# A change to a kernel

A Trainium2 kernel in Tile for eight cores. Each change is traced through the code before it is run; then its result is given, and at the end why.

## The inputs

From the reference program:

~~~python
D_MODEL = 1024
BATCH = 1
SEQ = 512
DEPTH = 1
HEAD_DIM = 64
MOBA_HEADS = 8
NSA_HEADS = 8
NSA_GROUPS = 2
NSA_HPG = NSA_HEADS // NSA_GROUPS
N_HEADS_TOTAL = MOBA_HEADS + NSA_HEADS
MOBA_WIDTH = MOBA_HEADS * HEAD_DIM
NSA_WIDTH = NSA_HEADS * HEAD_DIM
NSA_KV_WIDTH = NSA_GROUPS * HEAD_DIM
MOBA_BLOCK = 256
MOBA_TOPK = 3
CMP_LEN = 32
CMP_STRIDE = 16
CMP_HIDDEN = 256
SEL_BLOCK = 64
SEL_TOPN = 16
WINDOW = 512
NUM_BUCKETS = 32
MAX_DISTANCE = 1024
Q_CHUNK = 64
EPS = 1e-6
NEG = -1e30
BIG = 1e30
SPLIT_SIZES = (MOBA_WIDTH, MOBA_WIDTH, MOBA_WIDTH, MOBA_WIDTH, NSA_WIDTH, NSA_KV_WIDTH, NSA_KV_WIDTH, NSA_KV_WIDTH, NSA_KV_WIDTH, NSA_KV_WIDTH, NSA_KV_WIDTH, 3 * NSA_HEADS, NSA_WIDTH, 2 * D_MODEL)
IN_WIDTH = sum(SPLIT_SIZES)
kernel_name = 'hybrid_moba_nsa_gated_block'
_drawn_inputs = setup_float32
def setup_float32(seed: int = 0) -> dict:
    key = jax.random.key(0)
    ks = jax.random.split(key, 19)
    def normal(k, shape, s):
        return jax.random.normal(k, shape, jnp.float32) * s
    def gain(k, shape):
        return 1.0 + 0.1 * jax.random.normal(k, shape, jnp.float32)
    L = DEPTH
    flat = CMP_LEN * HEAD_DIM
    return {
        'x': normal(ks[0], (BATCH, SEQ, D_MODEL), 1.0),
        'norm_w': gain(ks[1], (L, D_MODEL)),
        'w_in': normal(ks[2], (L, D_MODEL, IN_WIDTH), D_MODEL ** -0.5),
        'q_norm_a': gain(ks[3], (L, HEAD_DIM)),
        'k_norm_a': gain(ks[4], (L, HEAD_DIM)),
        'q_norm_b': gain(ks[5], (L, HEAD_DIM)),
        'k_norm_cmp': gain(ks[6], (L, HEAD_DIM)),
        'k_norm_sel': gain(ks[7], (L, HEAD_DIM)),
        'k_norm_win': gain(ks[8], (L, HEAD_DIM)),
        'cmp_pos_k': normal(ks[9], (L, CMP_LEN, HEAD_DIM), 0.1),
        'cmp_w1_k': normal(ks[10], (L, flat, CMP_HIDDEN), flat ** -0.5),
        'cmp_w2_k': normal(ks[11], (L, CMP_HIDDEN, HEAD_DIM), CMP_HIDDEN ** -0.5),
        'cmp_pos_v': normal(ks[12], (L, CMP_LEN, HEAD_DIM), 0.1),
        'cmp_w1_v': normal(ks[13], (L, flat, CMP_HIDDEN), flat ** -0.5),
        'cmp_w2_v': normal(ks[14], (L, CMP_HIDDEN, HEAD_DIM), CMP_HIDDEN ** -0.5),
        'rel_bias': normal(ks[15], (NUM_BUCKETS, N_HEADS_TOTAL), 0.5),
        'w_branch_a': normal(ks[16], (L, MOBA_WIDTH, D_MODEL), MOBA_WIDTH ** -0.5),
        'w_branch_b': normal(ks[17], (L, NSA_WIDTH, D_MODEL), NSA_WIDTH ** -0.5),
        'w_out': normal(ks[18], (L, D_MODEL, D_MODEL), D_MODEL ** -0.5),
    }
def setup_float32(seed=0):
    import zlib
    import numpy as np
    out = dict(_drawn_inputs(seed))
    spreads = {}
    factors = {'norm_w': 3.103,
     'q_norm_a': 8.0,
     'k_norm_a': 8.0,
     'q_norm_b': 8.0,
     'k_norm_cmp': 8.0,
     'k_norm_sel': 8.0,
     'k_norm_win': 8.0,
     'cmp_pos_k': 8.0,
     'cmp_pos_v': 7.002}
    for name, (base, spread) in spreads.items():
        noise = np.random.default_rng([zlib.crc32(name.encode()), seed]).standard_normal(out[name].shape)
        drawn = base * np.exp(spread * noise) if base else spread * noise
        out[name] = jnp.asarray(drawn.astype(out[name].dtype))
    for name, factor in factors.items():
        out[name] = (out[name] * factor).astype(out[name].dtype)
    return out
def setup_inputs():
    return {k: jnp.asarray(v).astype(jnp.bfloat16) for k, v in setup_float32(0).items()}
~~~

## The kernel

This version passes the check below. Lines that stand in the diff are not repeated here, as marked.

~~~python
import math
import numpy as np
import concourse.bass as bass
from concourse import mybir
from concourse.masks import make_identity
BF = mybir.dt.bfloat16
F16 = mybir.dt.float16
F32 = mybir.dt.float32
ALU = mybir.AluOpType
ACTF = mybir.ActivationFunctionType
AX = mybir.AxisListType
GROUPS = [list(range(8))]
EPS = 1e-6
NEG = -1e30
def input_shard_spec():
    return {}
def _bucket(dist):
    nf = np.maximum(dist, 16).astype(np.float32)
    large = 16 + (np.log(nf / np.float32(16)) / np.float32(math.log(64)) * np.float32(16)).astype(np.int32)
    return np.where(dist < 16, dist, np.minimum(large, 31))
def _bf16(a):
    import ml_dtypes
    return np.ascontiguousarray(a.astype(ml_dtypes.bfloat16))
# ... lines 24 to 43 stand in the diff
        tc.sbuf_pool(name="wts", bufs=1) as wp,
        tc.sbuf_pool(name="act", bufs=1) as ap_,
        tc.sbuf_pool(name="work", bufs=3) as wk,
        tc.psum_pool(name="mm", bufs=4) as pm,
# ... lines 48 to 142 stand in the diff
            S.activation(out=sqj[:], in_=xt[:, i], func=ACTF.Square, accum_out=ss[:])
            rs = wk.tile([128, 1], F32, name="rs")
            rsqrt_mean(rs[:], ss[:], 1, 1.0 / 1024, "rst")
            xn = wk.tile([128, 1024], F16, name="xn")
            V.tensor_scalar(xn[:], xt[:, i], rs[:], None, ALU.mult)
# ... lines 148 to 303 stand in the diff
                    T.transpose(pps[:, j], pr[:, 128 * j : 128 * j + 128], idb[:])
# ... lines 305 to 342 stand in the diff
        pc = wk.tile([128, 4, 31], BF, name="pc")
# ... lines 344 to 350 stand in the diff
            T.transpose(pcps[0:31, i], pc[:, i], idb[:])
        pcT = wk.tile([32, 4, 128], BF, name="pcT")
        V.tensor_copy(pcT[0:31], pcps[0:31])
        for i in range(4):
            T.matmul(oc_ps[:, i], lhsT=pcT[0:31, i], rhs=vcmp[0:31], start=True, stop=True)
# ... lines 356 to 386 stand in the diff
                T.matmul(
                    fps[64 * h : 64 * h + 64],
                    lhsT=mT[:, r],
                    rhs=wout[:, r, 512 * h : 512 * h + 512],
                    start=r == 0,
                    stop=r == 7,
                )
        res = ap_.tile([128, 512], BF, name="res")
        V.tensor_tensor(out=res[:], in0=fps[:], in1=xs[:], op=ALU.add)
        fin = ap_.tile([128, 8, 512], BF, name="fin")
        with tc.collective(replica_groups=GROUPS, shared_outs=[fin[:]], sems=1) as cc:
            (recv,) = cc.sems
            inc = cc.remote_dma_broadcast_einops(fin[:], res[:], remote_sem=recv, repeat="R p f -> S p R f")
            cc.wait_inc(recv, inc, acquire=[fin[:]])
        for h in range(2):
            nc.sync.dma_start(
                out=out[0].rearrange("(r t) (h c) -> h t r c", t=64, h=2)[h], in_=fin[64 * h : 64 * h + 64]
            )
~~~

## The check

Each version is built for the chip and then run in the instruction-level simulator with its race detector on. The run must end, and the outputs must be finite and agree with the reference within bounds. A version can fail by a data race, a semaphore race, a deadlock, NaN or inf, wrong values, a read of memory that it has not written, or a refusal by the build. The simulator fills memory that was never written with NaN and refuses most reads of bytes that still belong to an earlier tile. Tile gives a tile its slot at its first write; tiles of one tag take their slots in the order in which the code first writes them, while other ready work may be reordered; a deadlock over slots is found when the kernel is built. The race detector takes semaphore waits and drains, with what follows from them, as order. Queue order serves between TensorE's matmuls and transposes, except in the row-tile case below; on another engine it does not order a compute instruction's write after an earlier compute instruction's read, whatever the distance. It also counts as data races, when nothing orders them, two engines on one PSUM bank and 32-partition quadrant, reads included; two matmuls from different row tiles of one tiling mode into one bank and quadrant; and two Pool instructions in which different Q7 cores both read or both write the same 16 partitions, the cores being counted from each operand's start partition. A wait on an engine's compute instruction covers its earlier compute instructions. Most reads of SBUF or PSUM bytes last written under another tensor's name are refused, padding included.

## Change 1, to the kernel above

~~~diff
--- before.py
+++ after.py
@@ -24,20 +24,21 @@
 def kernel(tc, ins, outs):
     nc = tc.nc
     out = outs[0]
-    pid = nc.sync.partition_id()
-    grp = pid // 4
+    V, S, P, T = nc.vector, nc.scalar, nc.gpsimd, nc.tensor
     x = ins["x"]
     w_in = ins["w_in"]
+    pid = nc.sync.partition_id()
+    pid_p = nc.gpsimd.partition_id()
+    pid_v = nc.vector.partition_id()
     onehot = np.zeros((32, 512), np.float32)
-    dist = 511 - np.arange(512)
-    onehot[_bucket(dist), np.arange(512)] = 1.0
+    onehot[_bucket(511 - np.arange(512)), np.arange(512)] = 1.0
     onehot_d = nc.inline_tensor(_bf16(onehot), name="onehot")
-    flip_d = nc.inline_tensor(_bf16(np.eye(128, dtype=np.float32)[::-1]), name="flip")
     t = np.arange(512)
-    cm = np.where((np.arange(31) * 16 + 31)[None] <= t[:, None], 0.0, NEG).astype(np.float32)
-    cmask_d = nc.inline_tensor(np.ascontiguousarray(cm.reshape(4, 128, 31).transpose(1, 0, 2)), name="cmask")
-    rowv = (t >= 31).astype(np.float32).reshape(4, 128).T
-    rowv_d = nc.inline_tensor(np.ascontiguousarray(rowv), name="rowvalid")
+    cst = np.zeros((128, 128), np.float32)
+    cmn = np.where((np.arange(31) * 16 + 31)[None] <= t[:, None], 0.0, NEG).astype(np.float32)
+    cst[:, 0:124] = cmn.reshape(4, 128, 31).transpose(1, 0, 2).reshape(128, 124)
+    cst[:, 124:128] = (t >= 31).astype(np.float32).reshape(4, 128).T
+    cst_d = nc.inline_tensor(cst, name="cst")
     bias_dram = nc.dram_tensor("bias_scratch", [2, 640], BF)
     with (
         tc.sbuf_pool(name="const", bufs=1) as cp,
@@ -48,95 +49,88 @@
         tc.psum_pool(name="tp", bufs=2) as pt,
         tc.psum_pool(name="pv", bufs=2) as pv,
     ):
-        V, S, P, T = nc.vector, nc.scalar, nc.gpsimd, nc.tensor
         xt = ap_.tile([128, 4, 1024], BF, name="xt")
         xr = x[0].rearrange("(k p) c -> p k c", p=128)
-        nw = cp.tile([128, 8], BF, name="nw")
-        w1s = wp.tile([128, 8, 5, 64], BF, name="w1s")
-        wkv = wp.tile([128, 8, 6, 64], BF, name="wkv")
-        wzg = wp.tile([128, 8, 67], BF, name="wzg")
-        wgm = wp.tile([128, 8, 2, 128], BF, name="wgm")
         wi = w_in[0].rearrange("(k p) c -> p k c", p=128)
-        nc.sync.dma_start(out=xt[:, 0], in_=xr[:, 0])
-        nc.sync.dma_start(out=nw[:], in_=ins["norm_w"][0].rearrange("(k p) -> p k", p=128))
-        for s, c0 in enumerate((0, 512, 1024, 1536, 2048)):
-            nc.sync.dma_start(out=w1s[:, :, s], in_=wi[:, :, bass.ds(pid * 64 + c0, 64)])
-        for k in range(1, 4):
-            nc.sync.dma_start(out=xt[:, k], in_=xr[:, k])
-        for s in range(6):
-            nc.sync.dma_start(out=wkv[:, :, s], in_=wi[:, :, bass.ds(grp * 64 + (2560 + 128 * s), 64)])
-        nc.sync.dma_start(out=wzg[:, :, 0:64], in_=wi[:, :, bass.ds(pid * 64 + 3352, 64)])
-        nc.sync.dma_start(out=wzg[:, :, 64:67], in_=wi[:, :, bass.ds(pid * 3 + 3328, 3)])
-        for a in range(2):
-            nc.sync.dma_start(out=wgm[:, :, a], in_=wi[:, :, bass.ds(pid * 128 + (3864 + 1024 * a), 128)])
-        gains = cp.tile([128, 6], BF, name="gains")
-        for h in range(2):
-            for j, nme in enumerate(("q_norm_a", "k_norm_a", "q_norm_b", "k_norm_sel", "k_norm_win", "k_norm_cmp")):
-                S.dma_start(out=gains[64 * h : 64 * h + 64, j : j + 1], in_=ins[nme][0, :, None])
+        wkv = wp.tile([128, 8, 128], BF, name="wkv")
+        wown = wp.tile([128, 8, 387], BF, name="wown")
+        wgm = wp.tile([128, 8, 256], BF, name="wgm")
+        for k in range(4):
+            S.dma_start(out=xt[:, k], in_=xr[:, k])
+        nc.sync.dma_start(out=wkv[:], in_=wi[:, :, bass.ds(pid * 128 + 2560, 128)])
+        for s, c0 in enumerate((0, 2048, 512, 1024, 1536, 3352)):
+            nc.sync.dma_start(out=wown[:, :, 64 * s : 64 * s + 64], in_=wi[:, :, bass.ds(pid * 64 + c0, 64)])
+        nc.sync.dma_start(out=wown[:, :, 384:387], in_=wi[:, :, bass.ds(pid * 3 + 3328, 3)])
+        par = cp.tile([22, 128], BF, name="par")
+        P.dma_start(out=par[0:8], in_=ins["norm_w"][0].rearrange("(k p) -> k p", p=128))
+        for j, nme in enumerate(("q_norm_a", "k_norm_a", "q_norm_b", "k_norm_sel", "k_norm_win", "k_norm_cmp")):
+            P.dma_start(
+                out=par[8 + j : 9 + j, :].rearrange("o (h d) -> o h d", h=2),
+                in_=ins[nme][:, None, :].broadcast_to([1, 2, 64]),
+            )
         relb = cp.tile([32, 2], BF, name="relb")
         rb = ins["rel_bias"].rearrange("b (s h) -> b s h", s=2)
-        nc.sync.dma_start(out=relb[:], in_=rb[:, :, bass.ds(pid, 1)].rearrange("b s h -> b (s h)"))
+        P.dma_start(out=relb[:], in_=rb[:, :, bass.ds(pid_p, 1)].rearrange("b s h -> b (s h)"))
         oh = cp.tile([32, 512], BF, name="oh")
-        S.dma_start(out=oh[:], in_=onehot_d[:, :])
-        cmask = cp.tile([128, 4, 31], F32, name="cmask")
-        S.dma_start(out=cmask[:], in_=cmask_d[:, :, :])
-        rowvt = cp.tile([128, 4], F32, name="rowvt")
-        S.dma_start(out=rowvt[:], in_=rowv_d[:, :])
-        post = cp.tile([32, 128], BF, name="post")
-        S.dma_start(out=post[:, 0:64], in_=ins["cmp_pos_k"][0])
-        S.dma_start(out=post[:, 64:128], in_=ins["cmp_pos_v"][0])
-        w1c = wp.tile([128, 32, 256], BF, name="w1c")
-        nc.sync.dma_start(out=w1c[0:64], in_=ins["cmp_w1_k"][0].rearrange("(l d) h -> d l h", d=64))
-        nc.sync.dma_start(out=w1c[64:128], in_=ins["cmp_w1_v"][0].rearrange("(l d) h -> d l h", d=64))
+        P.dma_start(out=oh[:], in_=onehot_d[:, :])
+        cstt = cp.tile([128, 128], F32, name="cstt")
+        P.dma_start(out=cstt[:], in_=cst_d[:, :])
+        lj_p = pid_p % 4
+        for b, nme in enumerate(("cmp_pos_k", "cmp_pos_v")):
+            P.dma_start(out=par[14:22, 64 * b : 64 * b + 64], in_=ins[nme][0, bass.ds(lj_p * 8, 8), :])
+        cmask = cstt[:, 0:124].rearrange("p (a b) -> p a b", a=4)
+        rowvt = cstt[:, 124:128]
+        nc.sync.dma_start(out=wgm[:], in_=wi[:, :, bass.ds(pid * 256 + 3864, 256)])
+        w1c = wp.tile([128, 8, 256], BF, name="w1c")
         w2c = wp.tile([128, 2, 2, 64], BF, name="w2c")
+        lj = pid % 4
+        for b, nme in enumerate(("cmp_w1_k", "cmp_w1_v")):
+            nc.sync.dma_start(
+                out=w1c[64 * b : 64 * b + 64],
+                in_=ins[nme][0, bass.ds(lj * 512, 512), :].rearrange("(l d) h -> d l h", d=64),
+            )
         nc.sync.dma_start(out=w2c[:, 0], in_=ins["cmp_w2_k"][0].rearrange("(a p) d -> p a d", p=128))
         nc.sync.dma_start(out=w2c[:, 1], in_=ins["cmp_w2_v"][0].rearrange("(a p) d -> p a d", p=128))
-        wab = wp.tile([128, 8, 1024], BF, name="wab")
-        nc.sync.dma_start(out=wab[0:64], in_=ins["w_branch_a"][0].rearrange("(r d) n -> d r n", d=64))
-        nc.sync.dma_start(out=wab[64:128], in_=ins["w_branch_b"][0].rearrange("(r d) n -> d r n", d=64))
-        wout = wp.tile([128, 8, 1024], BF, name="wout")
-        nc.sync.dma_start(out=wout[:], in_=ins["w_out"][0].rearrange("(r p) n -> p r n", p=128))
-        xs = wp.tile([128, 512], BF, name="xs")
-        for h in range(2):
-            nc.sync.dma_start(out=xs[64 * h : 64 * h + 64, :], in_=x[0, bass.ds(pid * 64, 64), 512 * h : 512 * h + 512])
         idf = cp.tile([128, 128], F16, name="idf")
         make_identity(nc, idf[:])
         idb = cp.tile([128, 128], BF, name="idb")
         V.tensor_copy(idb[:], idf[:])
         flip = cp.tile([128, 128], BF, name="flip")
-        S.dma_start(out=flip[:], in_=flip_d[:, :])
+        P.memset(flip[:], 0.0)
+        P.affine_select(
+            out=flip[:], in_=flip[:], compare_op=ALU.not_equal, fill=1.0, base=-127, pattern=[[1, 128]], channel_multiplier=1
+        )
         mhalf = cp.tile([128, 8], F32, name="mhalf")
         V.memset(mhalf[:], -0.5)
-        g32 = cp.tile([128, 6], F32, name="g32")
-        V.tensor_copy(g32[:], gains[:])
-        V.tensor_scalar(g32[:, 0:1], g32[:, 0:1], 0.125, None, ALU.mult)
-        V.tensor_scalar(g32[:, 2:3], g32[:, 2:3], 0.125, None, ALU.mult)
-        nw32 = cp.tile([128, 8], F32, name="nw32")
-        V.tensor_copy(nw32[:], nw[:])
+        parps = pt.tile([128, 22], BF, name="tp")
+        T.transpose(parps[:], par[:], idb[0:22, 0:22])
+        part = cp.tile([128, 22], F32, name="part")
+        V.tensor_copy(part[:], parps[:])
+        nw32 = part[:, 0:8]
+        posT = part[:, 14:22]
+        gk = cp.tile([128, 4], F32, name="gk")
+        for j, (q, k) in enumerate(((8, 9), (10, 11), (10, 12), (10, 13))):
+            V.scalar_tensor_tensor(gk[:, j : j + 1], part[:, q : q + 1], 0.125, part[:, k : k + 1], ALU.mult, ALU.mult)
         bps = pm.tile([2, 512], F32, name="mm")
         T.matmul(bps[:], lhsT=relb[:], rhs=oh[:], start=True, stop=True)
         bsb = cp.tile([2, 640], BF, name="bsb")
         V.memset(bsb[:, 512:640], NEG)
         V.tensor_copy(bsb[:, 0:512], bps[:])
-        nc.sync.dma_start(out=bias_dram[:, :], in_=bsb[:])
+        P.dma_start(out=bias_dram[:, :], in_=bsb[:])
         ub = cp.tile([128, 2, 512], BF, name="ub")
         ubr = cp.tile([128, 2, 512], BF, name="ubr")
         for h in range(2):
-            src = bass.AP(bias_dram, 640 * h, [[1, 128], [1, 512]])
-            nc.sync.dma_start(out=ubr[:, h], in_=src)
+            P.dma_start(out=ubr[:, h], in_=bass.AP(bias_dram, 640 * h, [[1, 128], [1, 512]]))
             ups = pm.tile([128, 512], F32, name="mm")
             T.matmul(ups[:], lhsT=flip[:], rhs=ubr[:, h], start=True, stop=True)
             V.tensor_copy(ub[:, h], ups[:])
-        posps = pt.tile([128, 128], BF, name="tp")
-        T.transpose(posps[:, 0:32], post[:], idb[0:32, 0:32])
-        posT = cp.tile([128, 32], BF, name="posT")
-        V.tensor_copy(posT[:], posps[:, 0:32])
         def rsqrt_mean(dst, ss, n, scale, tmp_name):
             tmp = wk.tile([128, 8], F32, name=tmp_name)
             p = ss.shape[0]
             V.tensor_scalar(tmp[0:p, 0:n], ss, scale, EPS, ALU.mult, ALU.add)
             P.tensor_tensor(out=dst, in0=tmp[0:p, 0:n], in1=mhalf[0:p, 0:n], op=ALU.pow)
         hT = ap_.tile([128, 8, 512], F16, name="hT")
+        kvps = pv.tile([128, 4, 2, 64], F32, name="pv")
         for i in range(4):
             sqj = wk.tile([128, 1024], BF, name="sqj")
             ss = wk.tile([128, 1], F32, name="ss")
@@ -148,156 +142,88 @@
             hps = pt.tile([128, 8, 128], F16, name="tp")
             for k in range(8):
                 T.transpose(hps[:, k], xn[:, 128 * k : 128 * k + 128], idf[:])
+            tok = slice(128 * i, 128 * i + 128)
+            for k in range(5, 8):
+                S.activation(out=hT[:, k, tok], in_=hps[:, k], func=ACTF.Copy, scale=nw32[:, k : k + 1])
             V.tensor_tensor(
-                out=hT[:, :, 128 * i : 128 * i + 128],
-                in0=hps[:],
-                in1=nw32[:, :, None].broadcast_to([128, 8, 128]),
-                op=ALU.mult,
-            )
-        vall = ap_.tile([128, 4, 3, 64], BF, name="vall")
+                out=hT[:, 0:5, tok], in0=hps[:, 0:5], in1=nw32[:, 0:5, None].broadcast_to([128, 5, 128]), op=ALU.mult
+            )
+            for k in range(8):
+                T.matmul(kvps[:, i], lhsT=hT[:, k, tok], rhs=wkv[:, k], start=k == 0, stop=k == 7)
+        kvs = ap_.tile([128, 2, 4, 256], F16, name="kvs")
+        V.tensor_copy(
+            kvs[:, :, 0].rearrange("p g (t d) -> p g t d", t=4), kvps[:].rearrange("p t g d -> p g t d")
+        )
+        V.tensor_copy(kvs[:, :, 1:4], kvs[:, :, 0:1].broadcast_to([128, 2, 3, 256]))
+        kvr = ap_.tile([128, 8, 4, 64], F16, name="kvr")
+        with tc.collective(replica_groups=GROUPS, shared_outs=[kvr[:]], sems=1) as cc:
+            (recv,) = cc.sems
+            inc = cc.remote_dma_broadcast_einops(
+                kvr[:].rearrange("p r t d -> p r (t d)"),
+                kvs[:].rearrange("p g s f -> p (g s) f"),
+                remote_sem=recv,
+                rearrange="R p S f -> S p R f",
+            )
+            cc.wait_inc(recv, inc, acquire=[kvr[:]])
+        wab = wp.tile([128, 8, 1024], BF, name="wab")
+        nc.sync.dma_start(out=wab[0:64], in_=ins["w_branch_a"][0].rearrange("(r d) n -> d r n", d=64))
+        nc.sync.dma_start(out=wab[64:128], in_=ins["w_branch_b"][0].rearrange("(r d) n -> d r n", d=64))
+        wout = wp.tile([128, 8, 1024], BF, name="wout")
+        nc.sync.dma_start(out=wout[:], in_=ins["w_out"][0].rearrange("(r p) n -> p r n", p=128))
+        xs = wp.tile([128, 512], BF, name="xs")
+        for h in range(2):
+            nc.sync.dma_start(out=xs[64 * h : 64 * h + 64, :], in_=x[0, bass.ds(pid * 64, 64), 512 * h : 512 * h + 512])
+        vall = ap_.tile([128, 4, 64], BF, name="vall")
         zs = ap_.tile([128, 4, 2, 64], F32, name="zs")
         tg = ap_.tile([128, 4, 3], F32, name="tg")
-        lowT = ap_.tile([64, 4, 512], F16, name="lowT")
-        upT = ap_.tile([128, 2, 512], F16, name="upT")
-        for i in range(4):
-            g1 = pm.tile([128, 8, 64], F32, name="mm")
-            g2 = pm.tile([128, 256], F32, name="mm")
+        qT = ap_.tile([128, 512], F16, name="qT")
+        kaT = ap_.tile([64, 512], F16, name="kaT")
+        qkn = ap_.tile([128, 4, 3, 64], F16, name="qkn")
+        for i in range(4):
+            tok = slice(128 * i, 128 * i + 128)
+            g1 = pm.tile([128, 512], F32, name="mm")
             for k in range(8):
-                lh = hT[:, k, 128 * i : 128 * i + 128]
-                st, sp = k == 0, k == 7
-                T.matmul(g1[:, 0:5], lhsT=lh, rhs=w1s[:, k], start=st, stop=sp)
-            for k in range(8):
-                lh = hT[:, k, 128 * i : 128 * i + 128]
-                st, sp = k == 0, k == 7
-                T.matmul(g2[:, 0:256], lhsT=lh, rhs=wkv[:, k, 2:6], start=st, stop=sp)
-            g3 = pm.tile([128, 128], F32, name="mm")
-            for k in range(8):
-                lh = hT[:, k, 128 * i : 128 * i + 128]
-                st, sp = k == 0, k == 7
-                T.matmul(g3[:, 0:67], lhsT=lh, rhs=wzg[:, k], start=st, stop=sp)
-            raw = wk.tile([128, 5, 64], F32, name="raw")
-            V.tensor_copy(raw[:, 0:2], g1[:, 0:2])
-            V.tensor_copy(raw[:, 2], g1[:, 4])
-            V.tensor_copy(raw[:, 3], g2[:, 0:64])
-            V.tensor_copy(raw[:, 4], g2[:, 128:192])
-            sq = wk.tile([128, 5, 64], F32, name="sq")
-            S.activation(out=sq[:], in_=raw[:], func=ACTF.Square)
-            s5 = wk.tile([128, 5], F32, name="s5")
-            V.tensor_reduce(s5[:], sq[:], AX.X, ALU.add)
-            r5 = wk.tile([128, 5], F32, name="r5")
-            rsqrt_mean(r5[:], s5[:], 5, 1.0 / 64, "rst")
-            qn = wk.tile([128, 8, 64], F16, name="qn")
-            V.tensor_tensor(
-                out=qn[:, 0:5], in0=raw[:], in1=r5[:, :, None].broadcast_to([128, 5, 64]), op=ALU.mult
-            )
-            V.tensor_copy(qn[:, 5], qn[:, 2])
-            V.tensor_copy(qn[:, 6], qn[:, 3])
-            tps = pt.tile([128, 6, 128], F16, name="tp")
-            tok = slice(128 * i, 128 * i + 128)
-            for j, src in enumerate((0, 1, 2, 4)):
-                T.transpose(tps[0:64, j], qn[:, src], idf[:])
-            T.transpose(tps[:, 4], qn[:, 4:6], idf[:])
-            T.transpose(tps[:, 5], qn[:, 5:7], idf[:])
-            for j, gi in enumerate((0, 1, 2, 4)):
-                V.tensor_scalar(lowT[:, j, tok], tps[0:64, j], g32[0:64, gi : gi + 1], None, ALU.mult)
-            for j, gi in enumerate((2, 3)):
-                V.tensor_scalar(upT[64:128, j, tok], tps[64:128, 4 + j], g32[64:128, gi : gi + 1], None, ALU.mult)
-            S.copy(vall[:, i, 0], g1[:, 2])
-            S.copy(vall[:, i, 1], g2[:, 64:128])
-            S.copy(vall[:, i, 2], g2[:, 192:256])
+                T.matmul(g1[:, 0:387], lhsT=hT[:, k, tok], rhs=wown[:, k], start=k == 0, stop=k == 7)
+            q3 = g1[:, 0:192].rearrange("p (a d) -> p a d", d=64)
+            sq = wk.tile([128, 3, 64], F32, name="sq")
+            S.activation(out=sq[:], in_=q3, func=ACTF.Square)
             th = wk.tile([128, 131], F32, name="th")
-            S.activation(out=th[:, 0:64], in_=g1[:, 3], func=ACTF.Tanh, scale=0.5)
-            S.activation(out=th[:, 64:131], in_=g3[:, 0:67], func=ACTF.Tanh, scale=0.5)
-            V.scalar_tensor_tensor(zs[:, i, 0], th[:, 0:64], 1.0, g1[:, 3], ALU.add, ALU.mult)
-            V.scalar_tensor_tensor(zs[:, i, 1], th[:, 64:128], 1.0, g3[:, 0:64], ALU.add, ALU.mult)
+            S.activation(out=th[:], in_=g1[:, 256:387], func=ACTF.Tanh, scale=0.5)
+            S.copy(vall[:, i], g1[:, 192:256])
+            s3 = wk.tile([128, 3], F32, name="s3")
+            V.tensor_reduce(s3[:], sq[:], AX.X, ALU.add)
+            r3 = wk.tile([128, 3], F32, name="r3")
+            rsqrt_mean(r3[:], s3[:], 3, 1.0 / 64, "rst")
+            V.tensor_tensor(out=qkn[:, i], in0=q3, in1=r3[:, :, None].broadcast_to([128, 3, 64]), op=ALU.mult)
+            V.scalar_tensor_tensor(zs[:, i], th[:, 0:128], 1.0, g1[:, 256:384], ALU.add, ALU.mult)
             V.tensor_scalar(tg[:, i], th[:, 128:131], 1.0, None, ALU.add)
-        kvps = pm.tile([128, 512], F32, name="mm")
-        for k in range(8):
-            T.matmul(kvps[:], lhsT=wkv[:, k, 0:2], rhs=hT[:, k], start=k == 0, stop=k == 7)
-        kvp = ap_.tile([128, 2, 32, 16], F16, name="kvp")
-        for h in range(2):
-            V.tensor_tensor(
-                out=kvp[:, h],
-                in0=kvps[:].rearrange("p (c l) -> p c l", l=16),
-                in1=posT[:, None, 16 * h : 16 * h + 16].broadcast_to([128, 32, 16]),
-                op=ALU.add,
-            )
-        hid = [pm.tile([128, 2, 32], F32, name="mm") for _ in range(2)]
-        for b in range(2):
-            pb = slice(64 * b, 64 * b + 64)
-            for hh in range(2):
-                for l in range(32):
-                    h, lo = divmod(l, 16)
-                    T.matmul(
-                        hid[b][:, hh, 0:31],
-                        lhsT=w1c[pb, l, 128 * hh : 128 * hh + 128],
-                        rhs=kvp[pb, h, h : h + 31, lo],
-                        start=l == 0,
-                        stop=l == 31,
-                    )
-        hx = ap_.tile([128, 4, 32], F32, name="hx")
-        V.memset(hx[:], 0.0)
-        for b in range(2):
-            V.tensor_copy(hx[:, 2 * b : 2 * b + 2, 0:31], hid[b][:, :, 0:31])
-        hu = ap_.tile([128, 4, 32], F32, name="hu")
-        V.tensor_tensor(out=hu[:], in0=hx[:], in1=hx[:], op=ALU.mult)
-        V.tensor_scalar(hu[:], hu[:], 0.044715, 1.0, ALU.mult, ALU.add)
-        V.tensor_tensor(out=hu[:], in0=hu[:], in1=hx[:], op=ALU.mult)
-        hth = ap_.tile([128, 4, 32], F32, name="hth")
-        S.activation(out=hth[:], in_=hu[:], func=ACTF.Tanh, scale=math.sqrt(2.0 / math.pi))
-        hg = ap_.tile([128, 4, 32], F16, name="hg")
-        V.scalar_tensor_tensor(hg[:], hth[:], 1.0, hx[:], ALU.add, ALU.mult)
-        cps = pm.tile([32, 2, 64], F32, name="mm")
-        for b in range(2):
-            for hh in range(2):
-                T.matmul(cps[0:31, b], lhsT=hg[:, 2 * b + hh, 0:31], rhs=w2c[:, b, hh], start=hh == 0, stop=hh == 1)
-        vcmp = ap_.tile([32, 64], BF, name="vcmp")
-        V.tensor_scalar(vcmp[0:31], cps[0:31, 1], 0.5, None, ALU.mult)
-        kcr = ap_.tile([32, 64], F32, name="kcr")
-        V.tensor_scalar(kcr[0:31], cps[0:31, 0], 0.5, None, ALU.mult)
-        kcs = ap_.tile([32, 64], F32, name="kcs")
-        ssk = ap_.tile([32, 1], F32, name="ssk")
-        S.activation(out=kcs[0:31], in_=kcr[0:31], func=ACTF.Square, accum_out=ssk[0:31])
-        rk = ap_.tile([32, 1], F32, name="rk")
-        rsqrt_mean(rk[0:31], ssk[0:31], 1, 1.0 / 64, "rst")
-        kcn = ap_.tile([32, 128], F16, name="kcn")
-        V.memset(kcn[:, 0:64], 0.0)
-        V.tensor_scalar(kcn[0:31, 64:128], kcr[0:31], rk[0:31], None, ALU.mult)
-        kcps = pt.tile([128, 32], F16, name="tp")
-        T.transpose(kcps[:, 0:31], kcn[0:31, :], idf[0:31, 0:31])
-        kcT = ap_.tile([128, 32], F16, name="kcT")
-        V.tensor_scalar(kcT[64:128, 0:31], kcps[64:128, 0:31], g32[64:128, 5:6], None, ALU.mult)
-        gsend = ap_.tile([128, 2, 512], BF, name="gsend")
-        for a in range(2):
-            gps = pm.tile([128, 512], F32, name="mm")
-            for k in range(8):
-                T.matmul(gps[:], lhsT=wgm[:, k, a], rhs=hT[:, k], start=k == 0, stop=k == 7)
-            S.activation(out=gsend[:, a], in_=gps[:], func=ACTF.Tanh, scale=0.5)
-        grecv = ap_.tile([128, 8, 2, 64], BF, name="grecv")
-        with tc.collective(replica_groups=GROUPS, shared_outs=[grecv[:]], sems=1) as cc:
-            (recv,) = cc.sems
-            inc = cc.remote_dma_broadcast_einops(
-                grecv[:], gsend[:], remote_sem=recv, rearrange="R p a (S t) -> S p R a t"
-            )
-            cc.wait_inc(recv, inc, acquire=[grecv[:]])
+            tps = pt.tile([128, 2, 128], F16, name="tp")
+            T.transpose(tps[:, 0], qkn[:, i, 0:2], idf[:])
+            T.transpose(tps[0:64, 1], qkn[:, i, 2], idf[:])
+            V.tensor_copy(qT[:, tok], tps[:, 0])
+            S.activation(out=kaT[:, tok], in_=tps[0:64, 1], func=ACTF.Copy, scale=gk[0:64, 0:1])
         rsum = ap_.tile([128, 4, 4], F32, name="rsum")
-        o_ps = {}
-        def attend(branch, qT, kT, vsrc, bias):
+        rinv = ap_.tile([128, 4, 4], F32, name="rinv")
+        ysb = ap_.tile([128, 2, 4, 64], BF, name="ysb")
+        def attend(branch, qTv, kTv, vv, bias):
             ops = pv.tile([128, 4, 64], F32, name="pv")
             for i in range(4):
                 n = 128 * (i + 1)
                 sps = pm.tile([128, 512], F32, name="mm")
-                T.matmul(sps[:, 0:n], lhsT=qT[:, 128 * i : 128 * i + 128], rhs=kT[:, 0:n], start=True, stop=True)
+                T.matmul(sps[:, 0:n], lhsT=qTv[:, 128 * i : 128 * i + 128], rhs=kTv[:, 0:n], start=True, stop=True)
                 sb = wk.tile([128, 512], F32, name="sb")
-                mx = wk.tile([128, 1], F32, name="mx")
+                nm = wk.tile([128, 1], F32, name="nm")
                 V.tensor_tensor_reduce(
-                    sb[:, 0:n], sps[:, 0:n], bias[:, 384 - 128 * i : 512], 1.0, -3e38, ALU.add, ALU.max, mx[:]
+                    sb[:, 0:n], sps[:, 0:n], bias[:, 384 - 128 * i : 512], -1.0, 3e38, ALU.add, ALU.min, nm[:]
                 )
-                nm = wk.tile([128, 1], F32, name="nm")
-                V.tensor_scalar(nm[:], mx[:], -1.0, None, ALU.mult)
                 pr = wk.tile([128, 512], BF, name="pr")
                 S.activation(
-                    out=pr[:, 0:n], in_=sb[:, 0:n], func=ACTF.Exp, bias=nm[:], accum_out=rsum[:, i, branch : branch + 1]
+                    out=pr[:, 0:n],
+                    in_=sb[:, 0:n],
+                    func=ACTF.Exp,
+                    bias=nm[:],
+                    scale=-1.0,
+                    accum_out=rsum[:, i, branch : branch + 1],
                 )
                 pps = pt.tile([128, 4, 128], BF, name="tp")
                 for j in range(i + 1):
@@ -305,38 +231,129 @@
                 pT = wk.tile([128, 4, 128], BF, name="pT")
                 V.tensor_copy(pT[:, 0 : i + 1], pps[:, 0 : i + 1])
                 for j in range(i + 1):
-                    T.matmul(ops[:, i], lhsT=pT[:, j], rhs=vall[:, j, vsrc], start=j == 0, stop=j == i)
+                    T.matmul(ops[:, i], lhsT=pT[:, j], rhs=vv[:, j], start=j == 0, stop=j == i)
             return ops
-        rinv = ap_.tile([128, 4, 4], F32, name="rinv")
-        ysb = ap_.tile([128, 4, 2, 64], BF, name="ysb")
-        oa_ps = attend(0, lowT[:, 0], lowT[:, 1], 0, ub[:, 0])
+        ysend = ap_.tile([128, 512], BF, name="ysend")
+        yrecv = ap_.tile([128, 8, 64], BF, name="yrecv")
+        def send_y(b):
+            pb = slice(64 * b, 64 * b + 64)
+            yps = pt.tile([128, 4, 128], BF, name="tp")
+            for i in range(4):
+                T.transpose(yps[pb, i], ysb[:, b, i], idb[:])
+            V.tensor_copy(ysend[pb], yps[pb].rearrange("p a b -> p (a b)"))
+            with tc.collective(replica_groups=GROUPS, shared_outs=[yrecv[pb]], sems=1) as cc:
+                (recv,) = cc.sems
+                inc = cc.remote_dma_broadcast_einops(
+                    yrecv[pb], ysend[pb], remote_sem=recv, rearrange="R p (S t) -> S p R t"
+                )
+                cc.wait_inc(recv, inc, acquire=[yrecv[pb]])
+        oa_ps = attend(0, qT[0:64], kaT[:], vall, ub[:, 0])
         V.reciprocal(rinv[:, :, 0], rsum[:, :, 0])
         ta = wk.tile([128, 4, 64], F32, name="ta")
         V.tensor_tensor(out=ta[:], in0=oa_ps[:], in1=rinv[:, :, 0:1].broadcast_to([128, 4, 64]), op=ALU.mult)
-        V.scalar_tensor_tensor(ysb[:, :, 0], ta[:], 0.25, zs[:, :, 0], ALU.mult, ALU.mult)
-        os_ps = attend(1, upT[64:128, 0], upT[64:128, 1], 1, ub[:, 1])
+        V.scalar_tensor_tensor(ysb[:, 0], ta[:], 0.25, zs[:, :, 0], ALU.mult, ALU.mult)
+        sqk = ap_.tile([128, 2, 4, 64], F32, name="sqk")
+        S.activation(out=sqk[:], in_=kvr[:, 2:6:2], func=ACTF.Square)
+        s8 = ap_.tile([128, 8], F32, name="s8")
+        V.tensor_reduce(s8[:], sqk[:].rearrange("p a t d -> p (a t) d"), AX.X, ALU.add)
+        r8 = ap_.tile([128, 8], F32, name="r8")
+        rsqrt_mean(r8[:], s8[:], 8, 1.0 / 64, "rst")
+        kn = ap_.tile([128, 2, 4, 64], F16, name="kn")
+        for a in range(2):
+            V.tensor_tensor(
+                out=kn[:, a],
+                in0=kvr[:, 2 + 2 * a],
+                in1=r8[:, 4 * a : 4 * a + 4, None].broadcast_to([128, 4, 64]),
+                op=ALU.mult,
+            )
+        nkT = ap_.tile([128, 2, 512], F16, name="nkT")
+        for a in range(2):
+            kps = pt.tile([128, 512], F16, name="tp")
+            for i in range(4):
+                T.transpose(kps[64:128, 128 * i : 128 * i + 128], kn[:, a, i], idf[:])
+            V.tensor_scalar(nkT[64:128, a], kps[64:128], gk[64:128, 1 + a : 2 + a], None, ALU.mult)
+        kcps = pt.tile([128, 528], F16, name="tp")
+        for i in range(4):
+            for b in range(2):
+                T.transpose(kcps[64 * b : 64 * b + 64, 128 * i : 128 * i + 128], kvr[:, b, i], idf[:])
+        win = ap_.tile([128, 31, 8], F16, name="win")
+        lv = pid_v % 4
+        V.tensor_tensor(
+            out=win[:],
+            in0=kcps[:, bass.ds(lv * 8, 496)].rearrange("p (c l) -> p c l", l=16)[:, :, 0:8],
+            in1=posT[:, None, :].broadcast_to([128, 31, 8]),
+            op=ALU.add,
+        )
+        hp = ap_.tile([128, 4, 31], F16, name="hp")
+        for b in range(2):
+            pb = slice(64 * b, 64 * b + 64)
+            hid = pm.tile([128, 2, 32], F32, name="mm")
+            for hh in range(2):
+                for l in range(8):
+                    T.matmul(
+                        hid[:, hh, 0:31],
+                        lhsT=w1c[pb, l, 128 * hh : 128 * hh + 128],
+                        rhs=win[pb, :, l],
+                        start=l == 0,
+                        stop=l == 7,
+                    )
+            V.tensor_copy(hp[:, 2 * b : 2 * b + 2], hid[:, :, 0:31])
+        hr = ap_.tile([128, 8, 124], F16, name="hr")
+        with tc.collective(replica_groups=GROUPS, shared_outs=[hr[:]], sems=1) as cc:
+            (recv,) = cc.sems
+            inc = cc.remote_dma_broadcast_einops(
+                hr[:], hp[:].rearrange("p a c -> p (a c)"), remote_sem=recv, repeat="R p f -> S p R f"
+            )
+            cc.wait_inc(recv, inc, acquire=[hr[:]])
+        send_y(0)
+        os_ps = attend(1, qT[64:128], nkT[64:128, 0], kvr[:, 3], ub[:, 1])
         V.reciprocal(rinv[:, :, 1], rsum[:, :, 1])
         V.tensor_tensor(out=rinv[:, :, 1], in0=rinv[:, :, 1], in1=tg[:, :, 1], op=ALU.mult)
         acc = ap_.tile([128, 4, 64], F32, name="acc")
         V.tensor_tensor(out=acc[:], in0=os_ps[:], in1=rinv[:, :, 1:2].broadcast_to([128, 4, 64]), op=ALU.mult)
-        ow_ps = attend(2, lowT[:, 2], lowT[:, 3], 2, ub[:, 1])
-        V.reciprocal(rinv[:, :, 2], rsum[:, :, 2])
-        V.tensor_tensor(out=rinv[:, :, 2], in0=rinv[:, :, 2], in1=tg[:, :, 2], op=ALU.mult)
-        t2 = wk.tile([128, 4, 64], F32, name="ta")
-        V.tensor_tensor(out=t2[:], in0=ow_ps[:], in1=rinv[:, :, 2:3].broadcast_to([128, 4, 64]), op=ALU.mult)
-        V.tensor_tensor(out=acc[:], in0=acc[:], in1=t2[:], op=ALU.add)
+        hx = ap_.tile([128, 124], F32, name="hx")
+        V.tensor_reduce(
+            hx[:], hr[:, bass.ds((pid_v // 4) * 4, 4), :].rearrange("p r f -> p f r"), AX.X, ALU.add
+        )
+        hu = ap_.tile([128, 124], F32, name="hu")
+        V.tensor_tensor(out=hu[:], in0=hx[:], in1=hx[:], op=ALU.mult)
+        V.tensor_scalar(hu[:], hu[:], 0.044715, 1.0, ALU.mult, ALU.add)
+        V.tensor_tensor(out=hu[:], in0=hu[:], in1=hx[:], op=ALU.mult)
+        hth = ap_.tile([128, 124], F32, name="hth")
+        S.activation(out=hth[:], in_=hu[:], func=ACTF.Tanh, scale=math.sqrt(2.0 / math.pi))
+        hg = ap_.tile([128, 4, 31], F16, name="hg")
+        V.scalar_tensor_tensor(hg[:].rearrange("p a c -> p (a c)"), hth[:], 1.0, hx[:], ALU.add, ALU.mult)
+        cps = pm.tile([32, 2, 64], F32, name="mm")
+        for b in range(2):
+            for hh in range(2):
+                T.matmul(cps[0:31, b], lhsT=hg[:, 2 * b + hh], rhs=w2c[:, b, hh], start=hh == 0, stop=hh == 1)
+        ckv = ap_.tile([32, 2, 64], F32, name="ckv")
+        V.tensor_scalar(ckv[0:31], cps[0:31], 0.5, None, ALU.mult)
+        vcmp = ap_.tile([32, 64], BF, name="vcmp")
+        V.tensor_copy(vcmp[0:31], ckv[0:31, 1])
+        kcs = ap_.tile([32, 64], F32, name="kcs")
+        ssk = ap_.tile([32, 1], F32, name="ssk")
+        S.activation(out=kcs[0:31], in_=ckv[0:31, 0], func=ACTF.Square, accum_out=ssk[0:31])
+        rk = ap_.tile([32, 1], F32, name="rk")
+        rsqrt_mean(rk[0:31], ssk[0:31], 1, 1.0 / 64, "rst")
+        kcn = ap_.tile([32, 64], F16, name="kcn")
+        V.tensor_scalar(kcn[0:31], ckv[0:31, 0], rk[0:31], None, ALU.mult)
+        kcp2 = pt.tile([128, 32], F16, name="tp")
+        T.transpose(kcp2[64:128, 0:31], kcn[0:31], idf[0:31, 0:31])
+        kcT = ap_.tile([128, 32], F16, name="kcT")
+        V.tensor_scalar(kcT[64:128, 0:31], kcp2[64:128, 0:31], gk[64:128, 3:4], None, ALU.mult)
         oc_ps = pv.tile([128, 4, 64], F32, name="pv")
         sps = pm.tile([128, 4, 32], F32, name="mm")
         for i in range(4):
             T.matmul(
                 sps[:, i, 0:31],
-                lhsT=upT[64:128, 0, 128 * i : 128 * i + 128],
+                lhsT=qT[64:128, 128 * i : 128 * i + 128],
                 rhs=kcT[64:128, 0:31],
                 start=True,
                 stop=True,
             )
         sc = wk.tile([128, 4, 31], F32, name="sc")
-        V.tensor_tensor(out=sc[:], in0=sps[:, :, 0:31], in1=cmask[:], op=ALU.add)
+        V.tensor_tensor(out=sc[:], in0=sps[:, :, 0:31], in1=cmask, op=ALU.add)
         mc = wk.tile([128, 4], F32, name="mc")
         V.tensor_reduce(mc[:], sc[:], AX.X, ALU.max)
         V.tensor_tensor(out=sc[:], in0=sc[:], in1=mc[:, :, None].broadcast_to([128, 4, 31]), op=ALU.subtract)
@@ -344,7 +361,7 @@
         S.activation(out=pc[:], in_=sc[:], func=ACTF.Exp)
         V.tensor_reduce(rsum[:, :, 3], pc[:], AX.X, ALU.add)
         V.reciprocal(rinv[:, :, 3], rsum[:, :, 3])
-        V.tensor_tensor(out=rinv[:, :, 3], in0=rinv[:, :, 3], in1=rowvt[:], op=ALU.mult)
+        V.tensor_tensor(out=rinv[:, :, 3], in0=rinv[:, :, 3], in1=rowvt, op=ALU.mult)
         V.tensor_tensor(out=rinv[:, :, 3], in0=rinv[:, :, 3], in1=tg[:, :, 0], op=ALU.mult)
         pcps = pt.tile([32, 4, 128], BF, name="tp")
         for i in range(4):
@@ -356,31 +373,43 @@
         t3 = wk.tile([128, 4, 64], F32, name="ta")
         V.tensor_tensor(out=t3[:], in0=oc_ps[:], in1=rinv[:, :, 3:4].broadcast_to([128, 4, 64]), op=ALU.mult)
         V.tensor_tensor(out=acc[:], in0=acc[:], in1=t3[:], op=ALU.add)
-        V.scalar_tensor_tensor(ysb[:, :, 1], acc[:], 0.125, zs[:, :, 1], ALU.mult, ALU.mult)
-        yps = pt.tile([128, 4, 128], BF, name="tp")
-        for i in range(4):
-            T.transpose(yps[:, i], ysb[:, i], idb[:])
-        ysend = ap_.tile([128, 512], BF, name="ysend")
-        V.tensor_copy(ysend[:], yps[:].rearrange("p a b -> p (a b)"))
-        yrecv = ap_.tile([128, 8, 64], BF, name="yrecv")
-        with tc.collective(replica_groups=GROUPS, shared_outs=[yrecv[:]], sems=1) as cc:
+        ow_ps = attend(2, qT[64:128], nkT[64:128, 1], kvr[:, 5], ub[:, 1])
+        V.reciprocal(rinv[:, :, 2], rsum[:, :, 2])
+        V.tensor_tensor(out=rinv[:, :, 2], in0=rinv[:, :, 2], in1=tg[:, :, 2], op=ALU.mult)
+        t2 = wk.tile([128, 4, 64], F32, name="ta")
+        V.tensor_tensor(out=t2[:], in0=ow_ps[:], in1=rinv[:, :, 2:3].broadcast_to([128, 4, 64]), op=ALU.mult)
+        V.tensor_tensor(out=acc[:], in0=acc[:], in1=t2[:], op=ALU.add)
+        V.scalar_tensor_tensor(ysb[:, 1], acc[:], 0.125, zs[:, :, 1], ALU.mult, ALU.mult)
+        gsend = ap_.tile([128, 2, 512], BF, name="gsend")
+        for a in range(2):
+            gps = pm.tile([128, 512], F32, name="mm")
+            for k in range(8):
+                T.matmul(gps[:], lhsT=wgm[:, k, 128 * a : 128 * a + 128], rhs=hT[:, k], start=k == 0, stop=k == 7)
+            S.activation(out=gsend[:, a], in_=gps[:], func=ACTF.Tanh, scale=0.5)
+        grecv = ap_.tile([128, 8, 2, 64], BF, name="grecv")
+        with tc.collective(replica_groups=GROUPS, shared_outs=[grecv[:]], sems=1) as cc:
             (recv,) = cc.sems
             inc = cc.remote_dma_broadcast_einops(
-                yrecv[:], ysend[:], remote_sem=recv, rearrange="R p (S t) -> S p R t"
-            )
-            cc.wait_inc(recv, inc, acquire=[yrecv[:]])
+                grecv[:], gsend[:], remote_sem=recv, rearrange="R p a (S t) -> S p R a t"
+            )
+            cc.wait_inc(recv, inc, acquire=[grecv[:]])
+        send_y(1)
         aps = pm.tile([128, 8, 64], F32, name="mm")
         bps2 = pm.tile([128, 8, 64], F32, name="mm")
-        for n in range(8):
-            for r in range(8):
-                T.matmul(aps[:, n], lhsT=wab[0:64, r, 128 * n : 128 * n + 128], rhs=yrecv[0:64, r], start=r == 0, stop=r == 7)
-                T.matmul(bps2[:, n], lhsT=wab[64:128, r, 128 * n : 128 * n + 128], rhs=yrecv[64:128, r], start=r == 0, stop=r == 7)
+        for b, ps in enumerate((aps, bps2)):
+            pb = slice(64 * b, 64 * b + 64)
+            for n in range(8):
+                for r in range(8):
+                    T.matmul(ps[:, n], lhsT=wab[pb, r, 128 * n : 128 * n + 128], rhs=yrecv[pb, r], start=r == 0, stop=r == 7)
         mT = ap_.tile([128, 8, 64], BF, name="mT")
         m1 = ap_.tile([128, 8, 64], F32, name="m1")
         m2 = ap_.tile([128, 8, 64], F32, name="m2")
-        V.scalar_tensor_tensor(m1[:], grecv[:, :, 0], 1.0, aps[:], ALU.add, ALU.mult)
-        V.scalar_tensor_tensor(m2[:], grecv[:, :, 1], 1.0, bps2[:], ALU.add, ALU.mult)
-        V.tensor_tensor(out=mT[:], in0=m1[:], in1=m2[:], op=ALU.add)
+        gv = grecv[:].rearrange("p r a t -> p (r a) t")
+        V.scalar_tensor_tensor(m1[:], gv[:, 0:8], 1.0, aps[:], ALU.add, ALU.mult)
+        for h in range(2):
+            hs = slice(4 * h, 4 * h + 4)
+            V.scalar_tensor_tensor(m2[:, hs], gv[:, 8 + 4 * h : 12 + 4 * h], 1.0, bps2[:, hs], ALU.add, ALU.mult)
+            V.tensor_tensor(out=mT[:, hs], in0=m1[:, hs], in1=m2[:, hs], op=ALU.add)
         fps = pm.tile([128, 512], F32, name="mm")
         for r in range(8):
             for h in range(2):
~~~

### Trace

1. Hunks in order.
 - Header: `pid`, `pid_p`, `pid_v` on three engines; `cst` merges the compressed mask and row-valid table; the `flip` constant becomes a Pool build.
 - Loads: `wkv` is 128 columns per core, `wown` 387, `wgm` 256; `par` [22,128] gathers gains, norm and positions; `w1c` keeps 8 of 32 positions.
 - Constants: `part`, `gk`, bias scratch moved to the Pool queue.
 - Token loop: `hT` is written by ScalarE and VectorE; `kvps` (tag pv) accumulates; a `kvr` exchange follows.
 - Projection: one `g1` bank per token tile, then `qT`, `kaT`.
 - Attention: negated scores; `send_y`; `nkT`, `kcps`, `win`, `hid`, the `hr` exchange.
 - Tail: compressed branch, window branch, gates, `m1`/`m2`/`mT`.

2. Do the column offsets stay in range and mean the right thing? The widths sum to 5912. `pid * 128 + 2560` runs from 2560 to 3456, ending at 3584. Cores 0 to 5 take the six NSA key/value fields, both groups each. Cores 6 and 7 compute other finite columns, landing in `kvr[:, 6]` and `[:, 7]`, which nobody reads. `pid * 256 + 3864` ends at 5912 for core 7, exactly the width. `wown` order is q_a, q_b, k_a, v_a, z_a, z_b, three gates. This matches `q3` 0:192, `vall` 192:256, `th` 256:387. Values line up.

3. Exchange of `kvs`: `"p g s f -> p (g s) f"` gives S = 4g+s, so cores 0–3 get group 0 and 4–7 group 1, the old `pid // 4`. All four copies are written (`0`, then `1:4`) before the send. `kvr[:, R]` is field R: 2 sel key, 3 sel value, 4 win key, 5 win value. The uses `kvr[:, 2:6:2]`, `kvr[:, 3]`, `kvr[:, 5]` agree.

4. Is every byte of `par` written before the transpose? Rows 0:8 norm, 8..13 gains (two 64-column copies each), 14:22 both position halves. All 22 rows by 128 columns are covered. The transpose has 22 columns, an even count, so the two-byte pairing leaves nothing odd. `posT` on core 5 holds positions 8..15, the same `pid % 4` as its `w1c` rows 512..1023.

5. `flip`: the select keeps zero where `-127 + p + j != 0` and fills 1 at p + j = 127, the old reversed identity. Both Pool instructions start at partition 0, so each core rereads its own 16 partitions.

6. Bias scratch: the Pool DMA writes `bias_dram`, then two Pool DMAs read it. Queue order alone would not order them, but both name the tracked DRAM tensor, as before, so a completion wait is generated. The highest element read is 127 + 511 = 638 of 640.

7. PSUM in the token loop: `kvps` is 4·2·64·4 = 2048 bytes, one bank. Groups i = 0..3 use disjoint columns and run one after another. The Trainium skill's PSUM page says `first_mm` clears bits and not data, so finished groups keep their sums. `hps` is read by ScalarE (k 5..7) and VectorE (0..4) in one bank; could they collide? Tile serialises same-bank accesses of two engines within a tensor, so no. `g1` has the same shape of sharing and the same closure.

8. Operand shapes: `V.scalar_tensor_tensor(zs[:, i], th[:, 0:128], 1.0, g1[:, 256:384], ...)` has an output of [128,2,64] against inputs of [128,128]. Is that refused? Both hold 128 contiguous elements per partition, and the hardware walks each operand by its own pattern. Whether the builder compares shapes stands on no printed line; old matmuls accepted 256 against [4,64], which is a different instruction. This remains a small doubt. There is one PSUM input only, which is legal.

9. Negated softmax: scale -1 gives sb = -(s+b); the min seeded with 3e38 gives nm = -max. `Exp` with scale -1 and bias nm is exp(s+b-max). Masked entries become +1e30 and exponentiate to 0. The first tile (n=128) and last (n=512) use `bias[:, 384:]` and `bias[:, 0:]`, as before. No inf arises.

10. Gains: q gain is folded into keys: `gk` 0 on `kaT` rows 0:64, 1 and 2 on `nkT`, 3 on `kcT`, rows 64:128. The duplicated halves in `par` supply both. The 0.125 appears once per product. Scores equal the old ones.

11. `win` reads `kcps[:, bass.ds(lv * 8, 496)]`, though only columns 0:512 of 528 are written. Does core 3 read unwritten bytes? lv=3 spans 24..519, but `[:, :, 0:8]` stops at 24 + 480 + 7 = 511. For lv=0 the last is 487. All touched elements were written by the transposes, and the token is 16c + 8·lv + l, the correct window. A PSUM read of fp16 at an element-aligned address is legal.

12. `hid`: for each b, one row tile writes one bank; the two b values use separate tiles of tag mm, so no cross-row-tile writes meet in a live bank. Each group runs l = 0..7. `hr` adds four partials starting at `(pid_v // 4) * 4`, 0 or 4; `hp` index 2b+hh matches `w2c[:, b, hh]`. The reduction output is fp32, so accumulation is not low precision.

13. `send_y(b)` writes, reads and sends only its half of `yps`, `ysend`, `yrecv`. Its copy of `yps[pb]` covers just the transposed partitions. `kcp2` transposes 31 rows to 64:128; its odd count can zero column 31, which is never read.

14. Slots: pv first writes go kvps, oa, os, oc, ow; each is released by its VectorE reader before the second following one. For tag tp, `kcps` precedes `yps`, then attend 1, `kcp2`, `pcps`; `kcp2` waits on `hr`, which depends only on earlier tiles. `aps`, `bps2`, `fps` fit in four. Every core runs the exchanges in one program, each with its own `sems=1`. No cycle appears.

15. Gates: core r, half a holds column block 2r+a, so `gv[:, 0:8]` is branch A and 8:16 branch B. `mT` halves h=0 and h=1 fill blocks 0:4 and 4:8 before the output matmuls. SBUF shrinks with `w1c` (16 KiB to 4 KiB).

16. Weighing: no race, stale read or wrong index was found. The riskiest new access is the dynamic `kcps` window, closed by the last element at 511. The leftover doubts are builder matters, namely the shape in step 8 and `%` on a core index. The forecast is a pass.

Verdict before the run: it passes the check (chance of passing: 73 in 100).

### Result

The version passed the check.

## Why change 1 passed

A near version produced NaN or inf:

~~~text
concourse.bass_interp.WorkerFailure: Worker process crashed during simulation: 1 (exit code 1), 2 (exit code 1), 4 (exit code 1), 5 (exit code 1), 6 (exit code 1), 7 (exit code 1), 8 (exit code 1)
Worker 1 raised bass_rust.NonfiniteError: tp_174 has 256 nan elements, 8.333333333333332%
(The other workers' errors are in this exception's `raised`, and on stderr.)
~~~

From that version to this one:

~~~diff
--- before.py
+++ after.py
@@ -62,5 +62,5 @@
             nc.sync.dma_start(out=wown[:, :, 64 * s : 64 * s + 64], in_=wi[:, :, bass.ds(pid * 64 + c0, 64)])
         nc.sync.dma_start(out=wown[:, :, 384:387], in_=wi[:, :, bass.ds(pid * 3 + 3328, 3)])
-        par = cp.tile([24, 128], BF, name="par")
+        par = cp.tile([22, 128], BF, name="par")
         P.dma_start(out=par[0:8], in_=ins["norm_w"][0].rearrange("(k p) -> k p", p=128))
         for j, nme in enumerate(("q_norm_a", "k_norm_a", "q_norm_b", "k_norm_sel", "k_norm_win", "k_norm_cmp")):
@@ -78,5 +78,5 @@
         lj_p = pid_p % 4
         for b, nme in enumerate(("cmp_pos_k", "cmp_pos_v")):
-            P.dma_start(out=par[16:24, 64 * b : 64 * b + 64], in_=ins[nme][0, bass.ds(lj_p * 8, 8), :])
+            P.dma_start(out=par[14:22, 64 * b : 64 * b + 64], in_=ins[nme][0, bass.ds(lj_p * 8, 8), :])
         cmask = cstt[:, 0:124].rearrange("p (a b) -> p a b", a=4)
         rowvt = cstt[:, 124:128]
@@ -103,10 +103,10 @@
         mhalf = cp.tile([128, 8], F32, name="mhalf")
         V.memset(mhalf[:], -0.5)
-        parps = pt.tile([128, 24], BF, name="tp")
-        T.transpose(parps[:], par[:], idb[0:24, 0:24])
-        part = cp.tile([128, 24], F32, name="part")
+        parps = pt.tile([128, 22], BF, name="tp")
+        T.transpose(parps[:], par[:], idb[0:22, 0:22])
+        part = cp.tile([128, 22], F32, name="part")
         V.tensor_copy(part[:], parps[:])
         nw32 = part[:, 0:8]
-        posT = part[:, 16:24]
+        posT = part[:, 14:22]
         gk = cp.tile([128, 4], F32, name="gk")
         for j, (q, k) in enumerate(((8, 9), (10, 11), (10, 12), (10, 13))):
~~~

The place where the near version broke is the packing of small parameters into `par`: `T.transpose(parps[:], par[:], idb[0:22, 0:22])` reads the whole tile. The DMAs write rows 0:8 (`par[0:8]`), rows 8 to 13 (`par[8 + j : 9 + j, :]` for six gains, both 64-column copies) and rows 14:22 (`par[14:22, 64 * b : 64 * b + 64]`, b = 0 and 1). That makes 22 rows of 128 columns with no hole.

The near version had `par` of 24 rows and put the positions at `par[16:24, ...]`, so no line wrote rows 14 and 15. The simulator fills unwritten memory with NaN. Two rows of 128 are 256 elements, and the transposed tile [128, 24] holds 3072, of which 256 is 8.333 per cent. This is the count and share in the message, and `tp_174` carries the tag of `parps`; the count and share fix the size at 3072 elements, which no other printed tile of tag `tp` has.

In the near version no printed line uses columns 14 and 15 after the copy into `part`, so the failure lay in moving the hole. The deciding rule, the NaN fill, is stated with the check. What a chip would do with the near version was not run.

The trace in hindsight. The forecast was right. Step 4 decided it: it listed rows 0:8, 8..13 and 14:22 and found all 22 written before the transpose, which is exactly what the near version lacked. The pass settles, for the builder and simulator, the doubts left in steps 8 and 16: the [128,2,64] output against [128,128] inputs was accepted, and so was `%` on a core index. Step 11's window holds on recount: 24 + 480 + 7 = 511, inside the 512 written columns.

To carry over. When several small loads are packed into one tile that is then transposed whole, add up the written row ranges against the tile's height; a gap left between ranges reaches the transpose's output even if no later line uses those columns.
